# A change to a kernel

A Trainium2 kernel in raw Bass. Each change is traced through the code before it is run; then its result is given, and at the end why.

## The inputs

From the reference program:

~~~python
D_MODEL = 1024
BATCH = 1
SEQ = 256
DEPTH = 2
GRID_W = 64
CTX_LEN = 256
HEAD_DIM = 64
BLOCK = 128
WINDOW = 128
ROPE_BASE = 10000.0
NORM_EPS = 1e-6
NEG_INF = -1e30
N_BRANCH = 4
BRANCH_WIDTH = 256
RW_HEADS = 4
RW_WIDTH = RW_HEADS * HEAD_DIM
RW_DECAY_LORA = 64
RW_AAA_LORA = 64
RW_MV_LORA = 32
RW_GATE_LORA = 128
RW_GN_EPS = 64e-5
SW_HEADS = 4
SW_KV_HEADS = 2
MLA_HEADS = 4
MLA_NOPE = 64
MLA_ROPE = 32
MLA_V = 64
MLA_Q_RANK = 256
MLA_KV_RANK = 128
GA_HEADS = 4
GA_KV_HEADS = 2
D_FF = 3584
N_EXPERTS = 8
TOP_K = 2
D_FF_EXPERT = 3584
MOE_BLOCK = 128
IN_WIDTHS = (4 * RW_WIDTH,
             SW_HEADS * HEAD_DIM, SW_KV_HEADS * HEAD_DIM, SW_KV_HEADS * HEAD_DIM,
             MLA_Q_RANK, MLA_KV_RANK, MLA_ROPE,
             GA_HEADS * HEAD_DIM, GA_KV_HEADS * HEAD_DIM, GA_KV_HEADS * HEAD_DIM,
             N_BRANCH * D_MODEL)
kernel_name = 'hybrid_flow_backbone'
~~~

The reference program's inputs, by name, type and shape:

~~~text
x: float32 [1, 256, 1024]
c: float32 [1, 1024]
ctx: float32 [1, 256, 1024]
c_ctx: float32 [1024]
w_mod: float32 [2, 1024, 6144]
b_mod: float32 [2, 6144]
norm1: float32 [2, 1024]
norm2: float32 [2, 1024]
w_in: float32 [2, 1024, 6560]
w_branch: float32 [2, 4, 256, 1024]
w_out: float32 [2, 1024, 1024]
rw_mu: float32 [2, 2, 1024]
rw_w0: float32 [2, 2, 256]
rw_w1: float32 [2, 2, 256, 64]
rw_w2: float32 [2, 2, 64, 256]
rw_a0: float32 [2, 2, 256]
rw_a1: float32 [2, 2, 256, 64]
rw_a2: float32 [2, 2, 64, 256]
rw_v0: float32 [1, 256]
rw_v1: float32 [1, 256, 32]
rw_v2: float32 [1, 32, 256]
rw_g1: float32 [2, 256, 128]
rw_g2: float32 [2, 128, 256]
rw_k_k: float32 [2, 256]
rw_k_a: float32 [2, 256]
rw_r_k: float32 [2, 256]
rw_ln_w: float32 [2, 256]
rw_ln_b: float32 [2, 256]
sw_sink: float32 [2, 4]
mla_q_norm: float32 [2, 256]
mla_w_uq: float32 [2, 256, 384]
mla_kv_norm: float32 [2, 128]
mla_w_ukv: float32 [2, 128, 512]
ga_q_norm: float32 [2, 64]
ga_k_norm: float32 [2, 64]
ffn_w1: float32 [1, 1024, 3584]
ffn_w3: float32 [1, 1024, 3584]
ffn_w2: float32 [1, 3584, 1024]
moe_router: float32 [1, 1024, 8]
moe_w1: float32 [1, 8, 1024, 3584]
moe_w3: float32 [1, 8, 1024, 3584]
moe_w2: float32 [1, 8, 3584, 1024]
final_norm: float32 [1024]
~~~

## The kernel

This version passes the check below. Parts that the changes do not touch are left out, as marked.

~~~python
import numpy as np
import concourse.bass as bass
from concourse import mybir
from contextlib import ExitStack
P = 128
D = 1024
KD = D // P
CTX = 256
LAT = 256
TOK = CTX + LAT
DEPTH = 2
UW = 2048
UC = UW // KD
RING = 4
MOE_RING = 7
HALF = UW // 2
CH = 128
NCH = TOK // CH
HD = 64
EXPERTS = 8
FF = 3584
FT = FF // P
PAIRS = FF // UC
SLOTS = 128
MOE_UNITS = 3 * PAIRS
# ... lines 26 to 31 stand in the diff
UNSPLIT = [2] + list(range(7, 2 * PAIRS, 4)) + [33, 38]
SPLIT = [q for q in range(MOE_UNITS) if q not in UNSPLIT]
MOD_UNITS = 6 * D // UC
# ... lines 35 to 54 left out
CN = {}
# ... lines 56 to 60 left out
    CN[_name] = _n
# ... lines 62 to 109 left out
QC, KC, VC, PTB = 20, 24, 28, 34
# ... lines 111 to 113 left out
ROWS = 43
# ... lines 115 to 124 left out
        rows, cols = key
        return self.ap[rows, cols.start - CTX:cols.stop - CTX]
class Book:
# ... lines 128 to 130 left out
    def tick(self, sem, *step):
        by = 1 + self.left_out.pop(sem.name, 0)
        self.count[sem.name] = self.count.get(sem.name, 0) + by
        self.marks[step] = (sem.name, self.count[sem.name])
        return sem, by
    def leave_out(self, sem):
        self.left_out[sem.name] = self.left_out.get(sem.name, 0) + 1
    def same(self, step, other):
        self.marks[other] = self.marks[step]
    def again(self, sem):
        self.count[sem.name] = 0
    def reached(self, sem):
        return self.count.get(sem.name, 0)
def backbone(nc, wstream, small, vecs, consts, router, xin, out, known):
# ... lines 145 to 147 left out
    with ctx:
        def sb(name, shape, dt=F32):
            return ctx.enter_context(nc.sbuf_tensor(name, shape, dt))
        def sem(name):
            return ctx.enter_context(nc.semaphore(name))
        ring = sb("ring", [P, RING, UW])
        high_at = nc.sbuf_base
        ring_at = high_at - 4 * RING * UW
        sb("weights_high_room", [P, 4, HALF])
        xT = sb("xT", [P, KD, TOK])
        hT_at = nc.sbuf_base
# ... lines 159 to 167 stand in the diff
        gain = sb("gain", [P, DEPTH, 2, KD, 2])
        mu0 = sb("mu0", [P, KD])
        omka = sb("omka", [P, 2])
        half = sb("half", [P, 2, 2, NCH])
# ... lines 172 to 181 left out
        rs = sb("rs", [P, 4])
        token_root = sb("token_root", [P, 4])
        bank = [ctx.enter_context(nc.psum_tensor(f"bank{i}", [P, TOK], F32)) for i in range(8)]
        unit_loaded = [sem(f"unit_loaded{i}") for i in range(RING)]
        moe_loaded = [sem(f"moe_loaded{i}") for i in range(MOE_RING)]
        unit_used = sem("unit_used")
        x_loaded, vec_loaded, const_loaded = sem("x_loaded"), sem("vec_loaded"), sem("const_loaded")
        small_loaded, router_loaded, out_stored = sem("small_loaded"), sem("router_loaded"), sem("out_stored")
        norm_mods_loaded = sem("norm_mods_loaded")
        early_mod_loaded = [sem(f"early_mod_loaded{i}") for i in range(EARLY_MODS - EARLY_RING)]
        products = sem("products")
        vectors = sem("vectors")
        scalars = sem("scalars")
        pooled = sem("pooled")
        tick = book.tick
        by_name = {s.name: s for s in (unit_used, products, vectors, scalars, pooled)}
        def done(*step):
            name, value = book.known.get(step, ("products", 1))
            return by_name[name], value
        def T(i, n=1):
            return arena[:, i, :] if n == 1 else arena[:, i:i + n, :]
        def V(name, i=0, n=1):
            return vec[:, VEC[name] + i:VEC[name] + i + n]
        def C(name, n=128, at=0):
            return cn[:, CN[name] + at:CN[name] + at + n]
        def S(name, at=0, n=128):
# ... lines 208 to 276 left out
        picked = sb("picked", [P, 2, 8])
# ... lines 278 to 280 left out
        pass_rank, pass_gate = sb("pass_rank", [P, 2, PASSES + 1]), sb("pass_gate", [P, 2, PASSES + 1])
        ftm = T(0, 4).rearrange("p a b -> p (a b)").rearrange("p (t d) -> p t d", t=2)
        acc = T(4, 4).rearrange("p a b -> p (a b)").rearrange("p (k t) -> p k t", k=KD)
        def part(name, shape, at):
            return nc.alloc_sbuf_tensor_at(name, shape, F32R, offset=at)
# ... lines 286 to 289 left out
        more = T(25, 12).rearrange("p a b -> p (a b)").rearrange("p (s w) -> p s w", s=MOE_RING - RING)
# ... lines 291 to 296 left out
                   "gates": (split_tiles("h_high_gates", 8), h_low),
# ... lines 298 to 316 left out
        def high_turn(q, wide):
            return split_units(wide).index(q)
# ... lines 319 to 333 left out
        def order_room(name, shape, at, dt=F32):
# ... lines 335 to 338 left out
        count8, place8, room8, more8, until8, since8, left8 = (
# ... lines 340 to 344 left out
        halves_of = (T(10)[0:SMALL, :], T(11)[0:SMALL, :])
        gact = T(12).rearrange("p (a f) -> p a f", a=2)
        ghid = T(13).rearrange("p (a f) -> p a f", a=2)
        ys = part("y_rows_high", [P, D], tile_at(21))
        yl = part("y_rows_low", [P, D], tile_at(41))
# ... lines 350 to 355 stand in the diff
        by_name.update({s.name: s for s in (e_products, e_scalars, e_vectors, moe_used)})
        def per_pass(s):
            return MOE_UNITS if s is moe_used else book.known.get(("pass", s.name), 1)
        def in_pass(i, *step):
            name, value = book.known.get(step, ("e_products", 1))
# ... lines 361 to 379 left out
        def _(sp):
# ... lines 381 to 389 left out
            for u in range(RING, DENSE_UNITS):
                if u in norm_mods_at:
                    part_, room_free = norm_mods_at[u]
# ... lines 393 to 447 left out
        def _(pe):
            def mm(o, lhsT, rhs, first=True, last=True):
                return nc.tensor.matmul(o, lhsT, rhs, start=first, stop=last)
# ... lines 451 to 457 left out
            half = [0]
# ... lines 459 to 464 left out
            def half_done(ins, j, *step):
                u, _ = half_at(j)
                ins.then_inc(*tick(unit_used if j % 2 else products, *step))
                book.same(step, ("used", j))
            def project(o, w, stage, l, cols, width=P):
                high, low = h_parts[stage]
                for k in range(KD):
                    pe.wait_ge(*done("h low", stage, l, k))
                    left = (w[0][:, k * P:k * P + width], w[1][:, k * P:k * P + width])
# ... lines 474 to 532 left out
                    ins = nc.tensor.matmul(bank[b][:, 2 * t:2 * t + 2], T(NSQ[tag[0]] + k)[:, at:at + P], C("ones", 2),
                                           start=first and t == 0, stop=last, skip_group_check=True)
# ... lines 535 to 860 left out
            def attention_in(l):
                outs, own_cols, lat = attention_products(l), slice(lo(l), TOK), slice(CTX, TOK)
                def product(n):
                    j, *w = next_half()
                    _, _, cols = outs[n]
# ... lines 866 to 979 left out
            def attention(l):
                pairs, mods = pairs_of(l), ATTENTION_MODS[l]
                def scores(n):
                    br, q, nk, _, hs = pairs[n]
# ... lines 984 to 993 left out
                    for a in range(0, nk, LAT):
                        masked = band and a == CTX
                        for s, h in enumerate(hs):
                            if br == 1:
                                left, right = T(QC + h)[0:96, q:q + P], T(KC + h)[0:96, a:a + LAT]
                            else:
                                tq, tk = ((SWQ, SWK), None, (GAQ, GAK))[br]
                                half_rows = slice(HD * (h // 2), HD * (h // 2) + HD)
                                left, right = T(tq + h % 2)[half_rows, q:q + P], T(tk)[half_rows, a:a + LAT]
# ... lines 1003 to 1008 left out
                def head(n):
                    br, q, nk, _, hs = pairs[n]
# ... lines 1011 to 1065 left out
            def merge(l):
                cols = slice(lo(l), TOK)
                last = len(pairs_of(l)) - 1
# ... lines 1069 to 1132 left out
            def dense_ffn(l):
# ... lines 1134 to 1150 left out
                last = range(FT - 3, FT)
# ... lines 1152 to 1192 left out
            def turn_tokens(half):
                for k in range(4):
                    pe.wait_ge(*done("h", 1, 2, 4 * half + k))
                for t, at in token_blocks(slice(CTX, TOK)):
# ... lines 1197 to 1200 left out
                    ins.then_inc(*tick(products, "tokens turned", i))
# ... lines 1202 to 1205 left out
            nc.tensor.matmul(bank[6][:, 8:16], C("ones"), picked[:, 0, :], start=False, stop=True, skip_group_check=True)
            mm(bank[6][:, 16:24], C("ones"), picked[:, 0, :], True, False)
            mm(bank[6][:, 16:24], C("ones"), picked[:, 1, :], False, True).then_inc(*tick(products, "ranks"))
            turn_tokens(0)
            turn_tokens(1)
            def gather_tokens(b, slots):
                for k in range(4):
                    for t in range(2):
# ... lines 1214 to 1234 stand in the diff
                        for o, left, cols, first, last in factors:
                            ins = mm(o, left[0].bitcast(F32), moe_slot(q)[0][:, cols], first, last)
                        return ins.then_inc(*tick(moe_used, kind, "spent", q))
                    high = moe_high(high_turn(q, wide))
                    pe.wait_ge(*(here("high", q) if split_here(q, wide) else before("next high", high_turn(q, wide))))
                    if not wide:
                        for o, left, cols, first, _ in factors:
                            mm(o, left[0], high[:, cols], first, False)
                        pe.wait_ge(*low_done)
                        for o, left, cols, _, last in factors:
                            ins = mm(o, left[0], low[:, cols], False, last)
                        return ins.then_inc(*tick(moe_used, kind, "spent", q))
# ... lines 1247 to 1255 stand in the diff
                def turn_hidden(p):
                    pe.wait_ge(*here("hidden", p))
                    if p >= 2:
                        pe.wait_ge(*here("hidden low", p - 2))
                    for c in range(2):
                        ins = nc.tensor.transpose(bank[5 - 3 * (p % 2)][:, c * P:(c + 1) * P],
                                                  ghid[:, p % 2, c * P:(c + 1) * P], C("ident"))
                    ins.then_inc(*tick(e_products, kind, "hidden turned", p))
                def scatter_last(g):
                    if g < 2:
                        pe.wait_ge(*before("y kept", g))
# ... lines 1267 to 1278 stand in the diff
                            else:
                                pe.wait_ge(half_added, small_turn(i) + (p - 1))
                        by_unit(q, [(bank[3 + p % 2][:], (xh[:, 4 * b + k, :], xl[:, 4 * b + k, :]),
                                     slice(k * TOK, (k + 1) * TOK), b == 0 and k == 0, b == 1 and k == 3)
# ... lines 1283 to 1293 stand in the diff
                    if p == 3:
                        for g in range(2, 4):
                            scatter_last(g)
                    if p == 5:
                        pe.wait_ge(*here("gates picked"))
                        pe.wait_ge(*here("added", 2))
                        for t in range(2):
                            mm(bank[0][:, LAT:LAT + 2], pm[:, 1, t, :], C("ones", 2), t == 0, t == 1)
# ... lines 1302 to 1323 stand in the diff
                    pe.wait_ge(*done("square", ("final",), k))
                    ins = token_sums(("final",), slice(CTX, TOK), 2, k, k == 0, k == KD - 1)
                if KD - 1 in some:
                    ins.then_inc(*tick(products, "mean square", ("final",)))
            pe.sem_inc(e_products, per_pass(e_products))
            pe.sem_inc(moe_used, MOE_UNITS)
            pe.wait_ge(*done("first picked"))
            for b in range(2):
                for t in range(2):
                    pe.wait_ge(*done("tokens kept", 2 * t + b))
                gather_tokens(b, SMALL).then_inc(*tick(products, "first gathered", b))
# ... lines 1335 to 1343 left out
            for g in range(4):
                if g >= 2:
                    pe.wait_ge(*done("last added", g - 2))
                else:
                    pe.wait_ge(*in_pass(again + (EXPERTS - 1), "y kept", g))
                    pe.wait_ge(*in_pass(again + (EXPERTS - 1), "gathered low", g))
# ... lines 1350 to 1355 left out
        def _(act):
            act.dma_start(cn[:, 0:FIRST_CN], consts[:, 0:FIRST_CN]).then_inc(const_loaded, 16)
            def f(o, i, func, **kw):
                return nc.scalar.activation(o, i, func, **kw)
# ... lines 1360 to 1388 left out
            def h_high(stage, l, k, cols):
                high, _ = h_parts[stage]
# ... lines 1391 to 1462 left out
            for l in range(DEPTH):
# ... lines 1464 to 1558 left out
                def across(n):
                    _, second = ends(groups[n][0])
# ... lines 1561 to 1565 left out
                def across_second(n):
                    first, _ = ends(groups[n][0])
                    copy(FW[first, 1], by_head(3, 0, first), ("W", "W product"), n)
                def solve(n):
                    _, second = ends(groups[n][0])
# ... lines 1571 to 1682 left out
                scale = [HD ** -0.5, 96 ** -0.5, HD ** -0.5]
# ... lines 1684 to 1696 left out
                def turned(n):
# ... lines 1698 to 1753 left out
                if l == 0:
                    weights_high(at + FFN_AT + 4)
                    def hidden_high(k):
                        act.wait_ge(*done("hidden", l, k))
                        f(hid_high[:, k % 4, :], T(k), ACT.Copy).then_inc(*tick(scalars, "hidden high", l, k))
                    for t in range(FT):
                        act.wait_ge(*done("w1", l, t))
                        if t >= 2:
                            act.wait_ge(*done("hidden", l, t - 2))
                        f(T(28 + t % 2), bank[t % 4][:], ACT.Silu).then_inc(*tick(scalars, "silu", l, t))
# ... lines 1764 to 1771 left out
            for i in (0, 2, 1, 3):
                act.wait_ge(*done("tokens turned", i))
                f(ftm[:, i // 2, i % 2 * 512:i % 2 * 512 + 512], bank[TURN_BANK[i]][:], ACT.Copy)\
                    .then_inc(*tick(scalars, "tokens kept", i))
            first_high(AHEAD - 1)
            def expert_pass(i, wide_next=False):
# ... lines 1778 to 1783 stand in the diff
                def before(*step):
                    return in_pass(i - 1, *step)
                def keep(o, src, after, *name):
                    act.wait_ge(*here(*after))
                    f(o, src, ACT.Copy).then_inc(*tick(e_scalars, kind, *name))
                def high(q):
# ... lines 1790 to 1794 left out
                    f(moe_high(high_turn(q, wide)), moe_slot(q)[0], ACT.Copy).then_inc(*tick(e_scalars, kind, "high", q))
                def next_high(q):
# ... lines 1797 to 1799 left out
                    f(moe_high(q), moe_slot(u)[0], ACT.Copy).then_inc(*tick(e_scalars, kind, "next high", q))
# ... lines 1801 to 1804 left out
                def gate(p):
                    act.wait_ge(*here("spent", 2 * p + 1))
                    if p >= 2:
                        act.wait_ge(*here("hidden", p - 2))
                    f(gact[:, p % 2, :], bank[3 + p % 2][:, 0:UC], ACT.Silu).then_inc(*tick(e_scalars, kind, "silu", p))
                def second_half(p):
                    act.wait_ge(*here("spent", 2 * p + 1))
                    if p >= 2:
                        act.wait_ge(*here("hidden", p - 2))
                    f(halves_of[p % 2], bank[3 + p % 2][SMALL:SLOTS, :], ACT.Copy).then_inc(half_out, 1)
# ... lines 1815 to 1825 stand in the diff
                        second_half(p)
# ... lines 1827 to 1848 stand in the diff
                        act.wait_ge(*here("spent", MOE_UNITS - 1))
# ... lines 1850 to 1855 stand in the diff
                pass_end(e_scalars, kind)
            for b in range(2):
                act.wait_ge(*done("first gathered", b))
                f(xh[:, 4 * b:4 * b + 4, 0:SMALL], bank[b][:, 0:4 * SMALL].rearrange("p (k t) -> p k t", k=4), ACT.Copy)\
                    .then_inc(*tick(scalars, "first kept", b))
# ... lines 1861 to 1875 left out
        def _(dve):
# ... lines 1877 to 1882 left out
            def chain(ins):
                fresh[0] += 1
                ins.then_inc(*tick(vectors, "chain", fresh[0]))
                own()
# ... lines 1887 to 1917 left out
                    ins = vx.tensor_tensor_scan(scan8[:, t, :], C("ones", 8), pick[:, t, :], 0.0, ALU.mult, ALU.add)
# ... lines 1919 to 1986 left out
            def scale_x(tag, cols, l=None, stage=None):
# ... lines 1988 to 1995 left out
                scale = bank[{"n1": 3, "n2": 4}[tag[0]]]
# ... lines 1997 to 2095 left out
                    ins = vx.tensor_tensor_scan(s[:, cc], C("ones"), w[:, cc], 0.0, ALU.mult, ALU.add)
# ... lines 2097 to 2135 left out
            def carry_across(l, m):
                _, second = ends(groups[m][0])
# ... lines 2138 to 2194 left out
            def mask_r(l, n):
                up, _ = ways(groups[n][0])
# ... lines 2197 to 2201 left out
            def mask_k(l, n, p):
                up, _ = ways(groups[n][0])
# ... lines 2204 to 2313 left out
            def attention(l):
                pairs = pairs_of(l)
                scale = [HD ** -0.5, 96 ** -0.5, HD ** -0.5]
# ... lines 2317 to 2433 left out
            for l in range(DEPTH):
# ... lines 2435 to 2451 left out
                if l == 0:
                    at = LAYER_START[l]
                    weights_low(at + FFN_AT + 4)
                    def hidden_low(k):
                        dve.wait_ge(*done("hidden high", l, k))
                        step(vx.tensor_tensor(hid_low[:, k, :], T(k), hid_high[:, k % 4, :].bitcast(F32), ALU.subtract),
                             "hidden low", l, k)
                    for t in range(FT):
                        if t % 2 == 0:
                            weights_low(at + FFN_AT + 2 * t + 6)
                        dve.wait_ge(*done("silu", l, t))
                        dve.wait_ge(*done("w3", l, t))
                        step(vx.tensor_tensor(T(t), T(28 + t % 2), bank[4 + t % 4][:], ALU.mult), "hidden", l, t)
# ... lines 2465 to 2471 left out
                    for t in range(KD):
                        dve.wait_ge(*done("down product", l, t))
                        residual(l, 2, t, bank[t])
# ... lines 2475 to 2480 stand in the diff
            def pick_tokens(e, wide):
                for t in range(2):
                    for at, numbers in slot_parts(wide):
                        ins = vx.tensor_scalar(pm[:, 0, t, at], numbers, pass_rank[:, t, bass.ds(e, 1)], None,
# ... lines 2485 to 2495 left out
            for b in range(2):
                dve.wait_ge(*done("first kept", b))
# ... lines 2498 to 2517 left out
            def order_experts():
                vx.memset(over_f[:], 0.0)
                chain(vx.scalar_tensor_tensor(left8[:], count8[:], 8.0, C("lane8", 8), ALU.mult, ALU.subtract))
                chain(vx.tensor_scalar(left8[:, 0:1], left8[:, 0:1], 16.0 * TOK, None, ALU.add))
                chain(vx.tensor_tensor(over8[:], by_rows_of(left8[:], 8), by_columns_of(left8[:], 8), ALU.is_gt))
                chain(vx.reduce_sum(place8[:], over8[:], AX.X))
# ... lines 2524 to 2529 stand in the diff
                    chain(vx.scalar_tensor_tensor(more8[:], left8[:], n * SMALL + 0.5, more8[:], ALU.is_gt, ALU.add))
            def turns():
                chain(vx.tensor_tensor_scan(until8[:], C("ones", 8), more8[:], 0.0, ALU.mult, ALU.add))
                chain(vx.tensor_tensor(since8[:], until8[:], more8[:], ALU.subtract))
# ... lines 2534 to 2538 left out
                chain(vx.tensor_tensor(chosen[:, 0:n, :], by_rows_of(place8[:], n), by_columns_of(C("iota", n, 1), n),
                                       ALU.is_equal))
                chain(vx.tensor_tensor(chosen[:, n:n + m, :], by_rows_of(until8[:], m), by_columns_of(C("iota", m), m),
                                       ALU.is_gt))
                chain(vx.tensor_tensor(chosen_of[:, n:n + m, :], by_rows_of(since8[:], m), by_columns_of(C("iota", m), m),
                                       ALU.is_le))
# ... lines 2545 to 2553 left out
                chain(vx.scalar_tensor_tensor(shift_of[:], C("iota", m), float(SMALL), shift_of[:], ALU.mult, ALU.add))
# ... lines 2555 to 2565 left out
            def pick_gates(i):
                for t in range(2):
                    for at, numbers in slot_parts(not is_small(i)):
                        ins = vx.tensor_scalar(pm[:, 1, t, at], numbers, pass_rank[:, t, bass.ds(i, 1)],
                                               pass_gate[:, t, bass.ds(i, 1)], ALU.is_equal, ALU.mult)
                return ins
# ... lines 2572 to 2577 stand in the diff
                def here(*step):
                    return in_pass(i, kind, *step)
                def before(*step):
                    return in_pass(i - 1, *step)
                def low(q):
# ... lines 2583 to 2586 left out
                    rest(q, high_turn(q, wide)).then_inc(*tick(e_vectors, kind, "low", q))
                def add_last(g):
                    dve.wait_ge(*here("scattered", g))
                    add_rows(g).then_inc(*tick(e_vectors, kind, "added", g))
                def hidden_low(p):
                    dve.wait_ge(*here("hidden kept", p))
                    to = slice(0, SLOTS if wide else SMALL)
                    rest_of = gl[:, 2 * p:2 * p + 2, :] if wide else gh[:, 2 * p:2 * p + 2, SMALL:SLOTS]
                    vx.tensor_tensor(rest_of, bank[5 - 3 * (p % 2)][:, 0:LAT].rearrange("p (k t) -> p k t", k=2)[:, :, to],
                                     gh[:, 2 * p:2 * p + 2, to].bitcast(F32), ALU.subtract)\
                        .then_inc(*tick(e_vectors, kind, "hidden low", p))
                def hidden(p):
                    dve.wait_ge(*here("silu", p))
                    if p >= 2:
                        dve.wait_ge(*here("hidden turned", p - 2))
                    vx.tensor_tensor(ghid[:, p % 2, :], gact[:, p % 2, :], bank[3 + p % 2][:, UC:2 * UC], ALU.mult)\
                        .then_inc(*tick(e_vectors, kind, "hidden", p))
# ... lines 2604 to 2607 left out
                def small_hidden(p):
                    dve.wait_ge(*here("silu", p))
                    if p >= 2:
# ... lines 2611 to 2617 stand in the diff
                rest(head, AHEAD - 1).then_inc(*tick(e_vectors, kind, "low", head))
                for p in range(PAIRS):
# ... lines 2620 to 2625 stand in the diff
                        add_half(p)
# ... lines 2627 to 2644 stand in the diff
                    rest_of = xl[:, 4 * b:4 * b + 4, :] if wide_next else xh[:, 4 * b:4 * b + 4, SMALL:SLOTS]
# ... lines 2646 to 2655 stand in the diff
                for n in range(2):
                    dve.wait_ge(*here("y high", n))
                    half_of = slice(n * 512, (n + 1) * 512)
# ... lines 2659 to 2664 stand in the diff
            for i in range(BIG_PASSES[-1] + 1):
                expert_pass(i, i + 1 in BIG_PASSES)
            with dve.Fori(BIG_PASSES[-1] + 1, EXPERTS) as i:
# ... lines 2668 to 2672 left out
            for g in range(4):
                dve.wait_ge(*done("last scattered", g))
# ... lines 2675 to 2685 left out
def layouts(x, ctx, c, c_ctx, w_mod, b_mod, norm1, norm2, w_in, w_branch, w_out, rw_mu, rw_w0, rw_w1, rw_w2,
# ... lines 2687 to 2691 left out
    def put(tiles):
        nonlocal n
        k, _, w = tiles.shape
# ... lines 2695 to 2718 left out
    def merge(l):
        gates = w_in[l].reshape(KD, P, -1)[:, :, 2464:]
# ... lines 2721 to 2750 left out
        wide = e[i, :2 * PAIRS].reshape(PAIRS, 2, P, KD // 2, 2, UC)
# ... lines 2752 to 2790 left out
    tokens = np.concatenate([ctx[0], x[0]], 0)
# ... lines 2792 to 2826 left out
    put("sin64", np.tile(np.sin(a), (4, 1)))
# ... lines 2828 to 2838 left out
    put("iota", np.tile(np.arange(256.0), (P, 1)))
# ... lines 2840 to 2850 left out
    for _ in range(2):
# ... lines 2852 to 2859 left out
~~~

## The check

Each version is built for the chip and then run in the instruction-level simulator with its race detector on. The run must end, and the outputs must be finite and agree with the reference within bounds. A version can fail by a data race, a semaphore race, a deadlock, NaN or inf, wrong values, a read of memory that it has not written, or a refusal by the build. The simulator fills memory that was never written with NaN and refuses most reads of bytes that still belong to an earlier tile.

## Change 1, to the kernel above

~~~diff
--- before.py
+++ after.py
@@ -26,6 +26,7 @@
 AHEAD = 3
 SMALL = SLOTS // 2
 BIG_PASSES = (1, 2)
+LARGEST = BIG_PASSES[0]
 LAST_TURN = 2
 AGAIN = 5
 PASSES = EXPERTS + AGAIN
@@ -159,9 +160,11 @@
         hT = sb("hT", [P, KD, TOK])
         arena_at = nc.sbuf_base
         arena = sb("arena", [P, NT, TOK])
+        vfirst_at = nc.sbuf_base
         vfirst = sb("vfirst", [P, 2, TOK])
         sm = sb("sm", [P, NSM])
         vec = sb("vec", [P, NVEC])
+        cn_at = nc.sbuf_base
         cn = sb("cn", [P, NCN])
         csil = sb("csil", [P, KD, 32])
         modT = sb("modT", [P, DEPTH, 48, 2])
@@ -350,6 +353,18 @@
         slot_gate = rs[:, 0:1]
         pm = T(23).rearrange("p (g t s) -> p g t s", g=2, t=2)
         ptg = part("slot_rows", [P, LAT], tile_at(24))
+        past_layers, past_tables = vfirst_at, (cn_at + 4 * CN["sin64"] + 31) // 32 * 32
+        gh2 = part("more_hidden", [P, FT, SLOTS], past_layers)
+        ptg2 = part("more_slot_rows", [P, LAT], past_layers + 4 * FT * SLOTS)
+        ghid2 = nc.alloc_sbuf_tensor_at("more_ghid", [P, UC], F32, offset=past_layers + 4 * (FT * SLOTS + LAT))
+        x2 = part("more_tokens", [P, KD, SLOTS], past_tables)
+        ys2 = part("more_rows_high", [P, D], past_tables)
+        halves2 = nc.alloc_sbuf_tensor_at("more_halves", [P, 2, UW // KD * 2], F32, offset=past_tables + 4 * D)
+        yl2 = part("more_rows_low", [P, D], past_tables + 4 * D)
+        slot_gate2 = rs[:, 1:2]
+        pm2 = T(ROWS).rearrange("p (g t s) -> p g t s", g=2, t=2)
+        more_products, more_scalars, more_vectors = sem("more_products"), sem("more_scalars"), sem("more_vectors")
+        by_name.update({s.name: s for s in (more_products, more_scalars, more_vectors)})
         e_products, e_scalars, e_vectors = sem("e_products"), sem("e_scalars"), sem("e_vectors")
         moe_used = sem("moe_used")
         half_out, half_added = sem("half_out"), sem("half_added")
@@ -1214,21 +1229,38 @@
                         ins = mm(bank[b][:, k * slots:(k + 1) * slots], ftm[:, t, (4 * b + k) * P:(4 * b + k + 1) * P],
                                  pm[:, 0, t, 0:slots], t == 0, t == 1)
                 return ins
-            def scatter_rows(g):
+            def gather_more():
+                for k in range(KD):
+                    for t in range(2):
+                        ins = mm(bank[3][:, k * SMALL:(k + 1) * SMALL], ftm[:, t, k * P:(k + 1) * P], pm2[:, 0, t, 0:SMALL],
+                                 t == 0, t == 1)
+                ins.then_inc(*tick(more_products, "more gathered"))
+            def turn_more(p):
+                pe.wait_ge(*done("more hidden", p))
+                if p >= 2:
+                    pe.wait_ge(*done("more hidden low", p - 2))
+                for c in range(2):
+                    ins = nc.tensor.transpose(bank[5 - 3 * (p % 2)][:, LAT + c * P:LAT + (c + 1) * P],
+                                              ghid2[:, c * P:(c + 1) * P], C("ident"))
+                ins.then_inc(*tick(more_products, "more turned", p))
+            def scatter_rows(g, more=False):
+                parts = [(ys, ptg), (yl, ptg)] + ([(ys2, ptg2), (yl2, ptg2)] if more else [])
                 for c in range(2):
                     cols = slice((2 * g + c) * P, (2 * g + c + 1) * P)
-                    mm(bank[g % 2][:, c * LAT:(c + 1) * LAT], ys[:, cols], ptg[:, :], True, False)
-                    ins = mm(bank[g % 2][:, c * LAT:(c + 1) * LAT], yl[:, cols], ptg[:, :], False, True)
+                    for n, (y, rows_at) in enumerate(parts):
+                        ins = mm(bank[g % 2][:, c * LAT:(c + 1) * LAT], y[:, cols], rows_at[:, :], n == 0,
+                                 n == len(parts) - 1)
                 return ins
             def expert_pass(i, wide_next=False):
                 wide = not is_small(i)
                 kind = "wide" if wide else "small"
                 slots_next = SLOTS if wide_next else SMALL
+                full = isinstance(i, int) and i == LARGEST
                 def here(*step):
                     return in_pass(i, kind, *step)
                 def before(*step):
                     return in_pass(i - 1, *step)
-                def by_unit(q, factors, low_done):
+                def by_unit(q, factors, low_done, more=(), more_room=()):
                     low = moe_slot(q)[1]
                     if not wide and q in UNSPLIT:
                         pe.wait_ge(moe_loaded[q % MOE_RING], i * (16 * MOE_UNITS // MOE_RING) + 16 * (q // MOE_RING + 1))
@@ -1247,9 +1279,15 @@
                     for o, left, cols, first, _ in factors:
                         mm(o, left[0], high[:, cols], first, False)
                         mm(o, left[1], high[:, cols], False, False)
+                    for room_free in more_room:
+                        pe.wait_ge(*room_free)
+                    for o, left, cols, first, _ in more:
+                        mm(o, left, high[:, cols], first, False)
                     pe.wait_ge(*low_done)
                     for o, left, cols, _, last in factors:
                         ins = mm(o, left[0], low[:, cols], False, last)
+                    for o, left, cols, _, last in more:
+                        ins = mm(o, left, low[:, cols], False, last)
                     return ins.then_inc(*tick(moe_used, kind, "spent", q))
                 book.again(moe_used)
                 book.again(e_products)
@@ -1267,12 +1305,16 @@
                         pe.wait_ge(*before("gathered low", g))
                     else:
                         pe.wait_ge(*here("added", g - 2))
-                    scatter_rows(g).then_inc(*tick(e_products, kind, "scattered", g))
+                    if isinstance(i, int) and i == LARGEST + 1:
+                        pe.wait_ge(*done("more y kept", 1))
+                    scatter_rows(g, isinstance(i, int) and i == LARGEST + 1).then_inc(*tick(e_products, kind, "scattered", g))
                 for p in range(PAIRS):
                     for b in range(2):
                         q = 2 * p + b
                         if q == 0:
                             pe.wait_ge(*before("gathered low", 1))
+                            if full:
+                                pe.wait_ge(*done("more tokens low"))
                         if b == 0 and p >= 2:
                             if wide:
                                 pe.wait_ge(*here("hidden", p - 2))
@@ -1283,11 +1325,16 @@
                                     for k in range(4)],
                                 None if not wide and q in UNSPLIT else
                                 here("low", q) if high_turn(q, wide) >= AHEAD - 1 else
-                                before("next low", high_turn(q, wide)))
+                                before("next low", high_turn(q, wide)),
+                                [(bank[6 + p % 2][:], x2[:, 4 * b + k, :], slice(k * TOK, (k + 1) * TOK),
+                                  b == 0 and k == 0, b == 1 and k == 3) for k in range(4)] if full else (),
+                                () if not full or b else [done("more half added", p - 2) if p >= 2 else before("y kept", p)])
                         if not wide and b == 0 and p >= 2:
                             turn_hidden(p - 2)
                     if wide and p or p == PAIRS - 1:
                         turn_hidden(p - 1)
+                    if full and p:
+                        turn_more(p - 1)
                     if p == 1:
                         for g in range(2):
                             scatter_last(g)
@@ -1302,22 +1349,45 @@
                         for t in range(2):
                             ins = nc.tensor.transpose(bank[0][:, t * P:(t + 1) * P], pm[:, 0, t, :], C("ident"))
                         ins.then_inc(*tick(e_products, kind, "gates turned"))
+                        if full:
+                            pe.wait_ge(*done("more gates picked"))
+                            pe.wait_ge(*here("added", 3))
+                            for t in range(2):
+                                mm(bank[1][:, LAT:LAT + 2], pm2[:, 1, t, :], C("ones", 2), t == 0, t == 1)
+                            for t in range(2):
+                                ins = nc.tensor.transpose(bank[1][:, t * P:(t + 1) * P], pm2[:, 0, t, :], C("ident"))
+                            ins.then_inc(*tick(more_products, "more gates turned"))
                 pe.wait_ge(*here("tokens picked"))
                 for b in range(2):
                     pe.wait_ge(*(here("added", 3) if b else here("gates kept")))
+                    if full and b:
+                        pe.wait_ge(*done("more gates kept"))
                     gather_tokens(b, slots_next).then_inc(*tick(e_products, kind, "gathered", b))
+                if isinstance(i, int) and i + 1 == LARGEST:
+                    pe.wait_ge(*done("more tokens picked"))
+                    gather_more()
                 for q in range(PAIRS):
                     if q == 0:
                         pe.wait_ge(*here("hidden low", PAIRS - 5))
+                        if full:
+                            pe.wait_ge(*done("more hidden low", PAIRS - 5))
                     if q >= PAIRS - 4:
                         pe.wait_ge(*here("hidden low", q))
+                        if full:
+                            pe.wait_ge(*done("more hidden low", q))
                     by_unit(2 * PAIRS + q,
                             [(bank[6 + n][:], (gh[:, 2 * q + c, :], gl[:, 2 * q + c, :]),
                               slice(c * D + n * 512, c * D + n * 512 + 512), q == 0 and c == 0, q == PAIRS - 1 and c == 1)
                              for c in range(2) for n in range(2)],
-                            None if not wide and 2 * PAIRS + q in UNSPLIT else here("low", 2 * PAIRS + q))
+                            None if not wide and 2 * PAIRS + q in UNSPLIT else here("low", 2 * PAIRS + q),
+                            [(bank[n][:], gh2[:, 2 * q + c, :],
+                              slice(c * D + n * 512, c * D + n * 512 + 512), q == 0 and c == 0, q == PAIRS - 1 and c == 1)
+                             for c in range(2) for n in range(2)] if full else (),
+                            [here("gathered low", b) for b in range(2)] if full and q == 0 else ())
                     if q == LAST_TURN:
                         turn_hidden(PAIRS - 1)
+                        if full:
+                            turn_more(PAIRS - 1)
                 pass_end(e_products, kind)
             def final_sums(some):
                 for k in some:
@@ -1778,6 +1848,7 @@
                 wide = not is_small(i)
                 kind = "wide" if wide else "small"
                 to = slice(0, SLOTS if wide else SMALL)
+                full = isinstance(i, int) and i == LARGEST
                 book.again(e_scalars)
                 def here(*step):
                     return in_pass(i, kind, *step)
@@ -1815,11 +1886,27 @@
                 def small_gate(p):
                     act.wait_ge(half_added, small_turn(i) + (p + 1))
                     f(gact[to, p % 2, :], halves_of[p % 2][:, 0:UC], ACT.Silu).then_inc(*tick(e_scalars, kind, "silu", p))
+                def more_half(p):
+                    if p >= 2:
+                        act.wait_ge(*done("more hidden", p - 2))
+                    f(halves2[0:SMALL, p % 2, :], bank[6 + p % 2][SMALL:SLOTS, :], ACT.Copy)\
+                        .then_inc(*tick(more_scalars, "more half out", p))
+                def more_gate(p):
+                    act.wait_ge(*done("more half added", p))
+                    f(halves2[0:SMALL, p % 2, 0:UC], halves2[0:SMALL, p % 2, 0:UC], ACT.Silu)\
+                        .then_inc(*tick(more_scalars, "more silu", p))
+                def keep_more(p):
+                    act.wait_ge(*done("more turned", p))
+                    f(gh2[:, 2 * p:2 * p + 2, 0:SMALL],
+                      bank[5 - 3 * (p % 2)][:, LAT:TOK].rearrange("p (k t) -> p k t", k=2)[:, :, 0:SMALL], ACT.Copy)\
+                        .then_inc(*tick(more_scalars, "more hidden kept", p))
                 f(es[:, 2:3], V("eps"), ACT.Silu)
                 for p in range(PAIRS):
                     high(2 * p + AHEAD)
                     if wide:
                         gate(p)
+                        if full:
+                            more_half(p)
                     else:
                         if p >= 2:
                             keep_hidden(p - 2)
@@ -1827,22 +1914,40 @@
                     high(2 * p + AHEAD + 1)
                     if not wide:
                         small_gate(p)
+                    if full:
+                        more_gate(p)
+                    if full and p:
+                        act.wait_ge(*done("more turned", p - 1))
                     if wide and p or p == PAIRS - 1:
                         keep_hidden(p - 1)
+                    if full and p:
+                        keep_more(p - 1)
                     if p == 5:
                         act.wait_ge(*here("gates turned"))
                         f(slot_gate, bank[0][:, LAT:LAT + 1], ACT.Copy)
                         keep(ptg[:, :], bank[0][:, 0:LAT], ("gates turned",), "gates kept")
+                        if full:
+                            act.wait_ge(*done("more gates turned"))
+                            f(slot_gate2, bank[1][:, LAT:LAT + 1], ACT.Copy)
+                            f(ptg2[:, :], bank[1][:, 0:LAT], ACT.Copy).then_inc(*tick(more_scalars, "more gates kept"))
                 for b in range(2):
                     slots_next = SLOTS if wide_next else SMALL
                     act.wait_ge(*here("spent", 2 * PAIRS - 1))
                     keep(xh[:, 4 * b:4 * b + 4, 0:slots_next],
                          bank[b][:, 0:4 * slots_next].rearrange("p (k t) -> p k t", k=4), ("gathered", b),
                          "gathered kept", b)
+                if isinstance(i, int) and i + 1 == LARGEST:
+                    act.wait_ge(*done("more gathered"))
+                    f(x2[:, :, 0:SMALL], bank[3][:].rearrange("p (k t) -> p k t", k=KD), ACT.Copy)\
+                        .then_inc(*tick(more_scalars, "more tokens kept"))
                 for q in range(2 * PAIRS + AHEAD, MOE_UNITS):
                     high(q)
                     if q == 2 * PAIRS + AHEAD + LAST_TURN:
+                        if full:
+                            act.wait_ge(*done("more turned", PAIRS - 1))
                         keep_hidden(PAIRS - 1)
+                        if full:
+                            keep_more(PAIRS - 1)
                 for q in range(AHEAD):
                     if q == AHEAD - 1:
                         act.wait_ge(*here("gates kept"))
@@ -1850,6 +1955,10 @@
                         for n in range(2):
                             f(ys[:, n * 512:(n + 1) * 512], bank[6 + n][:], ACT.Copy, scale=slot_gate)\
                                 .then_inc(*tick(e_scalars, kind, "y high", n))
+                        if full:
+                            for n in range(2):
+                                f(ys2[:, n * 512:(n + 1) * 512], bank[n][:], ACT.Copy, scale=slot_gate2)\
+                                    .then_inc(*tick(more_scalars, "more y high", n))
                     next_high(q)
                 act.wait_ge(*here("next high", AHEAD - 1))
                 f(es[:, 3:4], V("eps"), ACT.Copy)
@@ -2475,6 +2584,19 @@
                         if t >= 2:
                             add_square(("n1", 1), t - 1, slice(0, TOK))
                     weights_low(LAYER_START[1] + 2)
+            def pick_more():
+                for t in range(2):
+                    for at in (0, SMALL):
+                        ins = vx.tensor_scalar(pm2[:, 0, t, at:at + SMALL], C("iota", SMALL, SLOTS),
+                                               pass_rank[:, t, LARGEST:LARGEST + 1], None, ALU.is_equal)
+                return ins
+            def pick_more_gates():
+                for t in range(2):
+                    for at in (0, SMALL):
+                        ins = vx.tensor_scalar(pm2[:, 1, t, at:at + SMALL], C("iota", SMALL, SLOTS),
+                                               pass_rank[:, t, LARGEST:LARGEST + 1], pass_gate[:, t, LARGEST:LARGEST + 1],
+                                               ALU.is_equal, ALU.mult)
+                return ins
             def slot_parts(wide):
                 return [(slice(0, SLOTS), C("iota", SLOTS))] if wide else \
                     [(slice(a, a + SMALL), C("iota", SMALL)) for a in (0, SMALL)]
@@ -2524,6 +2646,8 @@
             def rooms():
                 chain(vx.tensor_scalar(room8[:], place8[:], BIG_PASSES[0] - 0.5, float(SLOTS - SMALL), ALU.is_gt, ALU.mult))
                 chain(vx.scalar_tensor_tensor(room8[:], place8[:], BIG_PASSES[-1] + 0.5, room8[:], ALU.is_lt, ALU.mult))
+                chain(vx.tensor_scalar(more8[:], place8[:], float(LARGEST), float(SMALL), ALU.is_equal, ALU.mult))
+                chain(vx.tensor_tensor(room8[:], room8[:], more8[:], ALU.add))
                 chain(vx.tensor_tensor(left8[:], count8[:], room8[:], ALU.subtract))
                 chain(vx.tensor_scalar(more8[:], left8[:], SMALL + 0.5, None, ALU.is_gt))
                 for n in (2, 3):
@@ -2572,6 +2696,7 @@
             def expert_pass(i, wide_next=False):
                 wide = not is_small(i)
                 first = isinstance(i, int) and i == 0
+                full = isinstance(i, int) and i == LARGEST
                 kind = "wide" if wide else "small"
                 slots_next = SLOTS if wide_next else SMALL
                 book.again(e_vectors)
@@ -2611,7 +2736,25 @@
                         dve.wait_ge(*here("hidden turned", p - 2))
                     vx.tensor_tensor(ghid[0:SMALL, p % 2, :], gact[0:SMALL, p % 2, :], halves_of[p % 2][:, UC:2 * UC],
                                      ALU.mult).then_inc(*tick(e_vectors, kind, "hidden", p))
+                def add_more(p):
+                    dve.wait_ge(*done("more half out", p))
+                    vx.tensor_tensor(halves2[0:SMALL, p % 2, :], halves2[0:SMALL, p % 2, :], bank[6 + p % 2][0:SMALL, :],
+                                     ALU.add).then_inc(*tick(more_vectors, "more half added", p))
+                def more_hidden(p):
+                    dve.wait_ge(*done("more silu", p))
+                    if p:
+                        dve.wait_ge(*done("more turned", p - 1))
+                    vx.tensor_tensor(ghid2[0:SMALL, :], halves2[0:SMALL, p % 2, 0:UC], halves2[0:SMALL, p % 2, UC:2 * UC],
+                                     ALU.mult).then_inc(*tick(more_vectors, "more hidden", p))
+                def more_hidden_low(p):
+                    dve.wait_ge(*done("more hidden kept", p))
+                    vx.tensor_tensor(gh2[:, 2 * p:2 * p + 2, SMALL:SLOTS],
+                                     bank[5 - 3 * (p % 2)][:, LAT:TOK].rearrange("p (k t) -> p k t", k=2)[:, :, 0:SMALL],
+                                     gh2[:, 2 * p:2 * p + 2, 0:SMALL].bitcast(F32), ALU.subtract)\
+                        .then_inc(*tick(more_vectors, "more hidden low", p))
                 dve.wait_ge(*before("next high", AHEAD - 1))
+                if full:
+                    vx.memset(ghid2[SMALL:SLOTS, :], 0.0)
                 if not wide:
                     vx.memset(ghid[SMALL:SLOTS, :, :], 0.0)
                 head = split_units(wide)[AHEAD - 1]
@@ -2620,6 +2763,8 @@
                     low(2 * p + AHEAD)
                     if wide:
                         hidden(p)
+                        if full:
+                            add_more(p)
                     else:
                         if p >= 2:
                             hidden_low(p - 2)
@@ -2627,18 +2772,28 @@
                     low(2 * p + AHEAD + 1)
                     if not wide:
                         small_hidden(p)
+                    if full and p:
+                        dve.wait_ge(*done("more hidden kept", p - 1))
                     if wide and p or p == PAIRS - 1:
                         hidden_low(p - 1)
+                    if full:
+                        if p:
+                            more_hidden_low(p - 1)
+                        more_hidden(p)
                     if p in (1, 3):
                         add_last(p - 1)
                         add_last(p)
                     if p == 2:
                         pick_gates(i).then_inc(*tick(e_vectors, kind, "gates picked"))
+                        if full:
+                            pick_more_gates().then_inc(*tick(more_vectors, "more gates picked"))
                     if first and p < len(beside):
                         beside[p]()
                     if p == 9:
                         dve.wait_ge(*here("gates turned"))
                         pick_tokens(i + 1, wide_next).then_inc(*tick(e_vectors, kind, "tokens picked"))
+                        if isinstance(i, int) and i + 1 == LARGEST:
+                            pick_more().then_inc(*tick(more_vectors, "more tokens picked"))
                 for b in range(2):
                     dve.wait_ge(*here("gathered kept", b))
                     dve.wait_ge(*here("hidden", PAIRS - 1))
@@ -2646,10 +2801,19 @@
                     vx.tensor_tensor(rest_of, bank[b][:, 0:4 * slots_next].rearrange("p (k t) -> p k t", k=4),
                                      xh[:, 4 * b:4 * b + 4, 0:slots_next].bitcast(F32), ALU.subtract)\
                         .then_inc(*tick(e_vectors, kind, "gathered low", b))
+                if isinstance(i, int) and i + 1 == LARGEST:
+                    dve.wait_ge(*done("more tokens kept"))
+                    vx.tensor_tensor(x2[:, :, SMALL:SLOTS], bank[3][:].rearrange("p (k t) -> p k t", k=KD),
+                                     x2[:, :, 0:SMALL].bitcast(F32), ALU.subtract)\
+                        .then_inc(*tick(more_vectors, "more tokens low"))
                 for q in range(2 * PAIRS + AHEAD, MOE_UNITS):
                     low(q)
                     if q == 2 * PAIRS + AHEAD + LAST_TURN:
+                        if full:
+                            dve.wait_ge(*done("more hidden kept", PAIRS - 1))
                         hidden_low(PAIRS - 1)
+                        if full:
+                            more_hidden_low(PAIRS - 1)
                 for q in range(AHEAD - 1):
                     dve.wait_ge(*here("next high", q))
                     rest(split_units(wide_next)[q], q).then_inc(*tick(e_vectors, kind, "next low", q))
@@ -2659,6 +2823,13 @@
                     vx.scalar_tensor_tensor(yl[:, half_of], bank[6 + n][:], slot_gate,
                                             ys[:, half_of].bitcast(F32), ALU.mult, ALU.subtract)\
                         .then_inc(*tick(e_vectors, kind, "y kept", n))
+                if full:
+                    for n in range(2):
+                        dve.wait_ge(*done("more y high", n))
+                        half_of = slice(n * 512, (n + 1) * 512)
+                        vx.scalar_tensor_tensor(yl2[:, half_of], bank[n][:], slot_gate2,
+                                                ys2[:, half_of].bitcast(F32), ALU.mult, ALU.subtract)\
+                            .then_inc(*tick(more_vectors, "more y kept", n))
                 dve.wait_ge(*here("y kept", 1))
                 vx.memset(mx[:, 3:4], 0.0)
                 pass_end(e_vectors, kind)
~~~

### Trace

1. Hunks in order.
- Constants: `LARGEST = 1`.
- Buffers: `vfirst_at` and `cn_at` are saved. `gh2` (14336 B), `ptg2` (1024 B) and `ghid2` (1024 B) lie from `vfirst_at`. `x2` and `ys2` share 4096 B at `past_tables`, and `halves2` and `yl2` share the next 4096 B. `pm2` is `T(43)`, `slot_gate2` is `rs[:, 1:2]`, and there are three semaphores.
- PE: `gather_more` (bank 3), `turn_more` (banks 5/2, columns 256:512), a longer `scatter_rows`, and `by_unit` with `more` and `more_room`. Up units also write bank 6/7, and down units also write banks 0/1. Gate turns go to bank 1.
- ACT: `more_half` (reads bank 6/7 rows 64:128), `more_gate`, `keep_more`, gate keeping, token keeping, `ys2`.
- DVE: `pick_more`, `pick_more_gates`, two `rooms` lines, `add_more` (reads bank 6/7 rows 0:64), `more_hidden`, `more_hidden_low`, the `ghid2` memset, token lows, `yl2`.

2. Overlays. `gh2`, `ptg2` and `ghid2` cover 16384 B from `vfirst_at`; `vfirst` is 4096 B of that, the rest falls in `sm` and perhaps `vec`. Does this destroy `V("eps")` or a live constant after `sin64`? NSM, NVEC and the CN widths are left out, so this stays open. Within the overlay, `yl2` is written after "more y high", which follows `spent` of the last unit, so `halves2` is dead by then. `ys2` likewise follows the last read of `x2` at unit 27.

3. `rooms`. For place 1, `room8` is 64 from the big-pass lines plus 64 from the new `is_equal` line, so 128. With the base 64 slots the capacity is 192. `pick_more` compares with `C("iota", SMALL, SLOTS)`, which is 128..191 of a 256-wide table. The wide pass takes 0..127, and the counts agree.

4. Values. `x2` columns 0:64 hold the high parts and 64:128 the low parts. One matmul gives the high sums in rows 0:64 and the low sums in rows 64:128. `more_half` moves the latter down and `add_more` adds them. In the down phase the two row halves both carry `slot_gate2`, because `pick_more_gates` fills both halves, and the scatter sums them. `ghid2` rows 64:128 are cleared by the memset before its first transpose, so that transpose reads only written rows.

5. Pass 0, bank 3. `gather_more` writes bank 3 after the up phase, whose last bank 3 user is p = 12. PE has run `turn_hidden(12)`, which waits `here("hidden", 12)`. That is DVE's product after ACT's half moves, so bank 3's readers are finished. Pass 1 rewrites bank 3 only after `done("more tokens low")`, which the q == 0 branch holds. Closed.

6. Turn banks. `turn_more(p-1)` writes the other half of the bank that `turn_hidden(p-1)` filled. Could ACT read it meanwhile? ACT waits `done("more turned", p - 1)` before `keep_hidden(p-1)`, and DVE waits `done("more hidden kept", p - 1)` before `hidden_low(p-1)`. PE returns to that bank at p+1, after "hidden low" and "more hidden low" of two turns before. The bank has one user at a time.

7. Deadlock. PE at p needs `high(2p+1)`, which ACT issues at the head of trip p-1, and `low(2p+1)` from DVE likewise. `more_hidden(p-1)` needs "more turned" p-2, which PE issues at the end of trip p-1. At the tail, ACT at q = 33 waits "more turned" 13, which PE issues after down unit q = 2 (unit 30); `high(30)` and `low(30)` are given at p = 13. "gathered low" in `more_room` needs spent 27 and the gathers, all earlier on PE. No cycle appears.

8. Banks 6 and 7 in the up phase of pass 1. At p = 0 `more_room` is `before("y kept", 0)` and at p = 1 it is `before("y kept", 1)`. From p = 2 it is `done("more half added", p - 2)`, and `add_more` itself waits "more half out". So reuse inside the loop is ordered. The last tenants are p = 12 in bank 6 and p = 13 in bank 7.

9. The down phase then writes banks 6 and 7. What orders unit 28 behind `more_half(13)` and `add_more(13)`, which read bank 7? PE after unit 27 runs `turn_hidden(12)` and `turn_more(12)`. The latter waits `done("more hidden", 12)`, which follows `add_more(12)`, so bank 6 is free. For bank 7 the next waits are "tokens picked" (DVE p = 9), "gates kept" (ACT p = 5), "added" 3 and "more gates kept" (ACT p = 5). Then at q == 0 come "hidden low" 9 and "more hidden low" 9. None concerns p = 13.

10. Inside `by_unit(28)` PE waits `here("high", 28)`. ACT issues that as `high(2 * p + AHEAD + 1)` with p = 12: 24 + 3 + 1 = 28. In ACT's order it precedes p = 13's `high(29)`, `gate(13)` and `more_half(13)`. Reaching that count therefore says nothing of `more_half(13)`.

11. Do `more_room` or `low_done` save it? The list at q == 0 is `here("gathered low", b)`, and DVE issues those after its whole p loop, so they do cover `add_more(13)`. But they stand after the loop `for o, left, cols, first, _ in factors: mm(o, left[0], high[:, cols], first, False)`. That loop already writes `bank[6 + n][:]`, with start true at c == 0 for n = 1, bank 7. `low_done` comes later still, and low 28 is DVE p = 12 anyway.

12. The overlap by machine. Unit 27 signals spent 27, and only then may ACT run `gate(13)` and `more_half(13)`, which reads bank 7 rows 64:128; `add_more(13)` reads rows 0:64 after that. PE goes on through two turns, 32 gather matmuls and the unit 28 high products into all 128 rows of bank 7. No semaphore joins these reads to that write. The Trainium skill's page on PSUM says the hardware does not arbitrate two engines in one bank and quadrant: it raises a collision, and colliding reads return wrong data. The 32 gathers may give the readers time, but nothing holds PE.

13. Remaining places. The down products into banks 0 and 1 do wait "gathered low" first. The `ys2` reads follow the last unit's `spent`. Pass 2's scatter waits `done("more y kept", 1)` before banks 0/1 are rewritten. The bank 1 gate turn waits "added" 3, and the b = 1 gather waits "more gates kept". These are ordered.

14. Weighing. The bank 7 write by unit 28 against the p = 13 readers is unordered on every schedule, and a race detector would report it even if timing hides it. The unseen overlay widths could bring wrong values, but that is only a possibility. The forecast is a data race in PSUM, at the start of the down phase of pass 1.

Verdict before the run: it fails with a data race (chance of passing: 10 in 100).

### Result

The version failed with a data race.

~~~text
PsumBankConflict: PSUM bank conflict (core 0): PE WRITE(bank7) and the earlier DVE READ(bank7) both use PSUM bank 7, partitions 0-31, and nothing orders them: the earlier instruction is DVE instruction #1990 and engine PE is only synchronized with DVE instructions through #1987.
Prior Instruction I-26923 : DVE TensorTensor wait:S[more_scalars]>=41 out=[dt.float32@more_halves_93_set+512:[[1024, 64], [1, 512]]] in=[dt.float32@more_halves_93_set+512:[[1024, 64], [1, 512]], dt.float32@bank7_set:[[512, 64], [1, 512]]] op=AluOpType.add  update:S[more_vectors]++1
Current Instruction I-15982 :  PE Matmult out=[dt.float32@bank7_set:[[512, 128], [1, 512]]] in=[dt.float32r@weights_high_50_set+2560:[[4096, 128], [1, 512]], dt.float32r@hidden_high_70_set:[[3584, 128], [1, 128]]] start_tensor_calc=True stop_tensor_calc=False tile_size=(128, 128) tile_position=(0, 0) 
~~~

## Trying a fix

Steps 9 to 12 found it. DVE #1990, waiting more_scalars >= 41, is add_more(13) reading bank7; the PE matmul is unit 28's n = 1 high product. #1987 is more_hidden(12), awaited by turn_more(12). PE needs "more half added" 13 before unit 28.

~~~diff
--- before.py
+++ after.py
@@ -1372,4 +1372,5 @@
                         if full:
                             pe.wait_ge(*done("more hidden low", PAIRS - 5))
+                            pe.wait_ge(*done("more half added", PAIRS - 1))
                     if q >= PAIRS - 4:
                         pe.wait_ge(*here("hidden low", q))
~~~

add_more(13) itself waits for more_half(13), so the new wait orders both bank 7 readers before unit 28. Both need only spent 27 and earlier turns, which PE issues before this wait, so no cycle appears. No semaphore count changes. The main risk is a fault that the race hid, above all an overlay over live constants, whose widths are not printed. Chance of passing: 80 in 100.

The patched version passed the check.

The run showed no race or wrong value in the simulator; the patched version was not run on a chip. The wait cures the fault. It gives up the overlap of unit 28's bank 6 products with the bank 7 readers; a wait before the gathers would also do. "Both need only spent 27 and earlier turns" is false: `high(29)` and `low(29)` come first and need unit 29 loaded. Reading #1987 as `more_hidden(12)` likely holds, but `rest` is left out.

## Why change 1 failed

The Trainium skill's PSUM page gives the rule: two engines that share a bank and quadrant need a semaphore between them, because the hardware does not arbitrate. Before the change banks 6 and 7 had no reader in the up phase, and `before("y kept", g)` in `scatter_last` covered the previous pass's readers. A chip could read wrong data.

The trace in hindsight. The forecast was right; steps 9 to 11 decided it.

Step 12 is false in "32 gather matmuls": `gather_tokens` runs 4 values of k by 2 of t, 8 per b, so 16 in all. The finding does not depend on it.

Step 12's ACT read is unordered too, though the message names only the DVE read. Step 2 left the overlays open because the widths around them are left out; the patched version passed, so the simulator showed no failure from them.

To carry over. When a change gives a PSUM bank a second tenant, take the last reader of the last trip and find a wait that covers it before the first matmul of the next phase that writes the bank, not before a later group inside the same unit.
